# A change to a kernel

A Trainium2 kernel in Tile for eight cores. Each change is traced through the code before it is run; then its result is given, and at the end why.

## The inputs

From the reference program:

~~~python
D_MODEL = 1024
BATCH = 1
SEQ = 2048
DEPTH = 2
N_A = DEPTH // 2
N_B = DEPTH - N_A
RET_HEADS = 4
RET_QK_DIM = D_MODEL // RET_HEADS
RET_V_DIM = 2 * RET_QK_DIM
RET_V_TOTAL = RET_HEADS * RET_V_DIM
RET_CHUNK = 128
A_IN_WIDTH = 2 * D_MODEL + 2 * RET_V_TOTAL
SWA_HEAD_DIM = 64
SWA_Q_HEADS = D_MODEL // SWA_HEAD_DIM
SWA_KV_HEADS = SWA_Q_HEADS // 8
SWA_GROUP = SWA_Q_HEADS // SWA_KV_HEADS
SWA_Q_WIDTH = SWA_Q_HEADS * SWA_HEAD_DIM
KV_WIDTH = SWA_KV_HEADS * SWA_HEAD_DIM
WINDOW = 128
BLOCK = 128
REL_BUCKETS = 32
REL_MAX_DIST = 128
EPS = 1e-6
kernel_name = "yoco_retention_swa_sink_hybrid"
_drawn_inputs = setup_float32
def setup_float32(seed: int = 0) -> dict:
    key = jax.random.key(0)
    ks = jax.random.split(key, 13)
    def nrm(k, shape, scale):
        return jax.random.normal(k, shape, jnp.float32) * scale
    return {
        "x": nrm(ks[0], (BATCH, SEQ, D_MODEL), 1.0),
        "a_norm_g": 1.0 + nrm(ks[1], (N_A, D_MODEL), 0.02),
        "a_w_in": nrm(ks[2], (N_A, D_MODEL, A_IN_WIDTH), D_MODEL ** -0.5),
        "a_w_out": nrm(ks[3], (N_A, RET_V_TOTAL, D_MODEL), RET_V_TOTAL ** -0.5),
        "kv_norm_g": 1.0 + nrm(ks[4], (D_MODEL,), 0.02),
        "w_kv": nrm(ks[5], (D_MODEL, 2 * KV_WIDTH), D_MODEL ** -0.5),
        "k_norm_g": 1.0 + nrm(ks[6], (SWA_HEAD_DIM,), 0.02),
        "rel_bias": nrm(ks[7], (REL_BUCKETS, SWA_Q_HEADS), 0.5),
        "b_norm_g": 1.0 + nrm(ks[8], (N_B, D_MODEL), 0.02),
        "b_w_in": nrm(ks[9], (N_B, D_MODEL, 2 * SWA_Q_WIDTH), D_MODEL ** -0.5),
        "b_q_norm_g": 1.0 + nrm(ks[10], (N_B, SWA_HEAD_DIM), 0.02),
        "b_sinks": nrm(ks[11], (N_B, SWA_Q_HEADS), 1.0),
        "b_w_out": nrm(ks[12], (N_B, SWA_Q_WIDTH, D_MODEL), SWA_Q_WIDTH ** -0.5),
    }
def setup_float32(seed=0):
    import zlib
    import numpy as np
    out = dict(_drawn_inputs(seed))
    spreads = {}
    factors = {'kv_norm_g': 8.0, 'k_norm_g': 8.0, 'b_norm_g': 8.0, 'b_q_norm_g': 8.0, 'b_sinks': 56.228}
    for name, (base, spread) in spreads.items():
        noise = np.random.default_rng([zlib.crc32(name.encode()), seed]).standard_normal(out[name].shape)
        drawn = base * np.exp(spread * noise) if base else spread * noise
        out[name] = __import__('jax').numpy.asarray(drawn.astype(out[name].dtype))
    for name, factor in factors.items():
        out[name] = (out[name] * factor).astype(out[name].dtype)
    return out
def setup_inputs():
    return {k: jnp.asarray(v).astype(jnp.bfloat16) for k, v in setup_float32(0).items()}
~~~

## The kernel

This version passes the check below. Parts that the changes do not touch are left out, as marked.

~~~python
import math
import ml_dtypes
import numpy as np
import concourse.bass as bass
import concourse.tile as tile
from concourse import mybir
from concourse.masks import make_identity
from concourse.libnrt import CoreAddress, get_dma_mask_from_physical, logical_to_physical_core_id
from concourse.kernels.custom_comms.mesh import (
    tile_mesh_allgather_device,
)
BF = mybir.dt.bfloat16
F16 = mybir.dt.float16
F32 = mybir.dt.float32
ALU = mybir.AluOpType
AF = mybir.ActivationFunctionType
AX = mybir.AxisListType
GROUP = [list(range(8))]
# ... lines 19 to 24 stand in the diff
    angle = (1.0 / (np.float32(10000.0) ** np.linspace(0.0, 1.0, 128, dtype=np.float32))).astype(np.float32)
    pos = np.arange(2048, dtype=np.float32)[:, None]
    ang = (pos * angle).astype(np.float32).astype(np.float64)
    cs = np.stack([np.cos(ang), np.sin(ang)], 0)
    cs = cs.reshape(2, 8, 256, 128).transpose(1, 3, 0, 2)
    lg = np.log(1.0 - 2.0 ** (-5.0 - np.arange(4)))
    i = np.arange(256)
    qd = np.exp((i[None, :] + 1 - 128) * lg[:, None])
    ck = cs.astype(np.float16)
    cq = (cs[:, :, None] * qd[None, None, :, None, :]).astype(np.float16)
    pc = np.zeros((8, 128, NPC), np.float32)
    j = np.arange(128)
    for jt in range(2):
        for h in range(4):
            pc[:, :, jt * 4 + h] = np.exp((127 - (j + jt * 128)) * lg[h]) / 16.0
            pc[:, :, 8 + jt * 4 + h] = np.exp((255 - (j + jt * 128)) * lg[h])
    for c in range(8):
        pc[c, :, 16] = np.exp(256 * lg[c // 2])
    pc[0, :, 17] = BIG
    pc[:, 1:, 18] = 1.0
    sscale = [float(np.exp(128 * lg[h]) / 16.0) for h in range(4)]
    tri = (j[:, None] <= i[None, :]).astype(np.float16)
    m = np.arange(384)
    dist = 255 - m
    valid = (dist >= 0) & (dist < 128) & (m < 383)
    d = np.clip(dist, 0, 127)
    df = np.maximum(d, 1).astype(np.float32)
    large = 16 + (np.log(df / np.float32(16)) / np.float32(math.log(8.0)) * np.float32(16)).astype(np.int32)
    bucket = np.where(d < 16, d, np.minimum(large, 31))
    oh = np.zeros((33, 384), np.float32)
    for mm in range(384):
        if valid[mm]:
            oh[bucket[mm], mm] = -1.0
        else:
            oh[32, mm] = 1.0
    return ck, cq, pc, tri, oh.astype(ml_dtypes.bfloat16), sscale
def kernel(tc, ins, outs):
    nc = tc.nc
    x_d = ins["x"][0]
    win_d = ins["a_w_in"][0]
    wout_d = ins["a_w_out"][0]
    wkv_d = ins["w_kv"]
    wb_d = ins["b_w_in"][0]
    wbo_d = ins["b_w_out"][0]
    out_d = outs[0][0]
    ck_np, cq_np, pc_np, tri_np, oh_np, sscale = make_tables()
    ck_c = nc.inline_tensor(ck_np, name="ck_tab")
    cq_c = nc.inline_tensor(cq_np, name="cq_tab")
    pc_c = nc.inline_tensor(pc_np, name="pc_tab")
    tri_c = nc.inline_tensor(tri_np, name="tri_tab")
    oh_c = nc.inline_tensor(oh_np, name="oh_tab")
    flip_c = nc.inline_tensor(np.ascontiguousarray(np.eye(128, dtype=np.float16)[::-1]), name="flip_tab")
    with (
        tc.sbuf_pool(name="c1", bufs=1) as cp,
        tc.sbuf_pool(name="wts", bufs=1) as wp,
        tc.sbuf_pool(name="wk", bufs=1) as sp,
        tc.psum_pool(name="ps", bufs=1) as pp,
        tc.tile_pool(name="dr", bufs=1, space=bass.MemoryType.DRAM) as dp,
    ):
        def mm_ps(shape=(128, 512), dt=F32):
# ... lines 85 to 92 stand in the diff
        for rt in range(2):
            t = cp.tile([128, 1024], BF, name=f"xr{rt}")
            nc.sync.dma_start(out=t[:], in_=x_d[rt * 128:(rt + 1) * 128, :])
            xr.append(t)
        ga = cp.tile([128, 8], BF, name="ga")
        gkv = cp.tile([128, 8], BF, name="gkv")
        gb = cp.tile([128, 8], BF, name="gb")
        ident = cp.tile([128, 128], F16, name="ident")
        with nc.allow_non_contiguous_dma("small vectors"):
            nc.scalar.dma_start(out=ga[:], in_=ins["a_norm_g"][0].rearrange("(k p) -> p k", p=128))
        identb = cp.tile([128, 128], BF, name="identb")
        make_identity(nc, identb[:])
        nc.vector.tensor_copy(ident[:], identb[:])
        wk = []
        for kt in range(8):
            t = wp.tile([128, 1024], BF, name=f"wk{kt}", tag="k2", bufs=11)
            nc.sync.dma_start(out=t[:], in_=win_d[kt * 128:(kt + 1) * 128, 1024:2048])
            wk.append(t)
        def hold(load, after):
            if after is not None:
                tc.add_manual_dep(load.ins, after.ins.name,
                                  mybir.DependencyInfo(mybir.DependencyClass.Sync, mybir.DependencyReason.DATA),
                                  reason="the exchange takes the DMA queues first")
        def wcols(src, lo, after=None):
            t = wtile("w")
            hold(nc.sync.dma_start(out=t[:], in_=src[:, lo:lo + 512].rearrange("(k p) f -> p k f", p=128)), after)
            return t
        def wrows(src, g, after=None):
            t = wtile("w")
            hold(nc.sync.dma_start(out=t[:].rearrange("p a b -> p (a b)").rearrange("p (k f) -> p k f", k=4),
                                   in_=src[g * 512:(g + 1) * 512, :].rearrange("(k p) f -> p k f", p=128)), after)
            return t
        def alltoall(out, in_):
            with tc.collective(replica_groups=GROUP, shared_outs=[out[:]], sems=1) as cc:
                inc = cc.remote_dma_broadcast_einops(out[:], in_[:], remote_sem=cc.sems[0],
                                                     rearrange="R P S F -> S P R F")
                cc.wait_inc(cc.sems[0], inc, acquire=[out[:]])
            return cc.last_trigger
        pid = nc.sync.partition_id()
        ck = cp.tile([128, 2, 256], F16, name="ck")
        nc.sync.dma_start(out=ck[:], in_=ck_c[bass.ds(pid, 1)].rearrange("o p a b -> (o p) a b"))
        pc = cp.tile([128, NPC], F32, name="pc")
        nc.sync.dma_start(out=pc[:], in_=pc_c[bass.ds(pid, 1)].rearrange("o p a -> (o p) a"))
        wv = [wcols(win_d, 2048 + h * 512) for h in range(2)]
        tri = cp.tile([128, 256], F16, name="tri")
        nc.sync.dma_start(out=tri[:], in_=tri_c[:, :])
        relb = cp.tile([33, 16], BF, name="relb")
        nc.vector.memset(relb[:], BIG)
        nc.sync.dma_start(out=relb[0:32, :], in_=ins["rel_bias"][:, :])
        oh = cp.tile([33, 384], BF, name="oh")
        nc.sync.dma_start(out=oh[:], in_=oh_c[:, :])
        wv += [wcols(win_d, 2048 + h * 512) for h in range(2, 4)]
        with nc.allow_non_contiguous_dma("small vectors"):
            nc.sync.dma_start(out=gkv[:], in_=ins["kv_norm_g"][:].rearrange("(k p) -> p k", p=128))
            nc.sync.dma_start(out=gb[:], in_=ins["b_norm_g"][0].rearrange("(k p) -> p k", p=128))
            gq = cp.tile([128, 1], BF, name="gq")
            gk = cp.tile([128, 1], BF, name="gk")
            for hf in range(2):
                nc.sync.dma_start(out=gq[hf * 64:(hf + 1) * 64, :], in_=ins["b_q_norm_g"][0].unsqueeze(1))
                nc.sync.dma_start(out=gk[hf * 64:(hf + 1) * 64, :], in_=ins["k_norm_g"][:].unsqueeze(1))
            snk = cp.tile([128, 16], BF, name="snk")
            nc.sync.dma_start(out=snk[:], in_=ins["b_sinks"][:, :].to_broadcast([128, 16]))
        flip = cp.tile([128, 128], F16, name="flip")
        nc.sync.dma_start(out=flip[:], in_=flip_c[:, :])
        wkv = cp.tile([128, 8, 256], BF, name="wkv")
        nc.sync.dma_start(out=wkv[:], in_=wkv_d.rearrange("(k p) f -> p k f", p=128))
        cq = wp.tile([128, 4, 2, 256], F16, name="cq", tag="f4", bufs=8)
        nc.sync.dma_start(out=cq[:], in_=cq_c[bass.ds(pid, 1)].rearrange("o p h a b -> (o p) h a b"))
        gtb = cp.tile([16, 384], BF, name="gtb")
        gdr = dp.tile([16, 384], BF, name="gdr")
        nb = cp.tile([128, 16, 3, 128], BF, name="nb")
# ... lines 164 to 166 left out
        half = cp.tile([128, 16], F32, name="half")
        nc.gpsimd.memset(half[:], -0.5)
        wz = sp.tile([128, 512], BF, name="sqo", bufs=2)
        nc.vector.memset(wz[:], 0.0)
        wps = mm_ps()
        for k in range(5):
            nc.tensor.matmul(wps[:], wz[:, 0:128], wz[:], start=k == 0, stop=k == 4)
        def rstd_of(ss, n, name, eps=EPS):
            w = ss.shape[1]
            r = sp.tile([128, w], F32, name=name + "r", bufs=4)
            e = sp.tile([128, w], F32, name=name + "e", bufs=4)
            nc.gpsimd.tensor_scalar(e[:], ss[:], 1.0 / n, eps, op0=ALU.mult, op1=ALU.add)
            nc.gpsimd.tensor_tensor(r[:], e[:], half[:, 0:w], op=ALU.pow)
            return r
        def rope(ps, cst, dst):
            pr = sp.tile([128, 2, 256], F16, name="pr", tag="k1", bufs=6)
            nc.scalar.copy(pr[:], ps[:].rearrange("p (a b) -> p a b", a=2))
            t1 = sp.tile([128, 2, 256], F16, name="t1", tag="k1", bufs=6)
            t2 = sp.tile([128, 2, 256], F16, name="t2", tag="k1", bufs=6)
            nc.vector.tensor_tensor(t1[:], pr[:], cst[:, 0:1, :].to_broadcast([128, 2, 256]), op=ALU.mult)
            nc.vector.tensor_tensor(t2[:], pr[:], cst[:, 1:2, :].to_broadcast([128, 2, 256]), op=ALU.mult)
            nc.vector.tensor_tensor(dst[:, 0, :], t1[:, 0, :], t2[:, 1, :], op=ALU.subtract)
            nc.vector.tensor_tensor(dst[:, 1, :], t1[:, 1, :], t2[:, 0, :], op=ALU.add)
        with tc.manual_schedule(engines={mybir.EngineType.PE, mybir.EngineType.DVE}):
            gaf = wp.tile([128, 8, 128], F16, name="gaf", tag="k2", bufs=11)
            nc.vector.tensor_copy(gaf[:], ga[:].unsqueeze(2).to_broadcast([128, 8, 128]))
            xT = wp.tile([128, 8, 256], F16, name="xT", tag="f4", bufs=8)
            for rt in range(2):
                tp = tp_ps(dt=BF)
                for kt in range(8):
                    nc.tensor.transpose(tp[:, kt * 128:(kt + 1) * 128], xr[rt][:, kt * 128:(kt + 1) * 128], identb[:])
                for hf in range(2):
                    nc.vector.tensor_tensor(
                        xT[:, hf * 4:hf * 4 + 4, rt * 128:(rt + 1) * 128],
                        tp[:, hf * 512:(hf + 1) * 512].rearrange("p (k c) -> p k c", k=4),
                        gaf[:, hf * 4:hf * 4 + 4, :], op=ALU.mult)
            rx = []
            epsx = []
            kps = [mm_ps() for _ in range(4)]
            for kt in range(8):
                for h in range(4):
                    wv2 = wk[kt][:, h * 256:(h + 1) * 256].rearrange("p (f two) -> p two f", two=2)
                    for e in range(2):
                        nc.tensor.matmul(kps[h][:, e * 256:(e + 1) * 256], wv2[:, e, :], xT[:, kt, :],
                                         start=(kt == 0 and e == 0), stop=(kt == 7 and e == 1))
            kT = []
            for h in range(4):
                t = cp.tile([128, 2, 256], F16, name=f"kT{h}")
                rope(kps[h], ck[:], t)
                kT.append(t)
            pcs = cp.tile([128, 16], F32, name="pcs")
            pcv = pc[:, 0:16].rearrange("p (a b h) -> p b a h", a=2, b=2)
            psv = pcs[:].rearrange("p (a b h) -> p b a h", a=2, b=2)
            for rt in range(2):
                sq = wp.tile([128, 1024], BF, name="sqs", tag="k2", bufs=11)
                ss = sp.tile([128, 1], F32, name="ss", bufs=4)
                nc.scalar.activation(sq[:], xr[rt][:], AF.Square, accum_out=ss[:])
                ex = cp.tile([128, 1], F32, name=f"ex{rt}")
                nc.gpsimd.tensor_scalar(ex[:], ss[:], 1.0 / 1024.0, EPS, op0=ALU.mult, op1=ALU.add)
                r = cp.tile([128, 1], F32, name=f"rx{rt}")
                nc.gpsimd.tensor_tensor(r[:], ex[:], half[:, 0:1], op=ALU.pow)
                ep = cp.tile([128, 1], F32, name=f"epsx{rt}")
                nc.gpsimd.tensor_scalar(ep[:], ex[:], EPS, None, op0=ALU.mult)
                r2 = cp.tile([128, 1], F32, name=f"r2{rt}")
                nc.vector.reciprocal(r2[:], ex[:])
                nc.vector.tensor_scalar(psv[:, rt], pcv[:, rt], r2[:, 0:1], None, op0=ALU.mult)
# ... lines 233 to 235 left out
        gkvf = cp.tile([128, 8], F32, name="gkvf")
        nc.gpsimd.tensor_copy(gkvf[:], gkv[:])
        for kt in range(8):
            nc.gpsimd.tensor_scalar(wkvs[:, kt, :], wkv[:, kt, :], gkvf[:, kt:kt + 1], None, op0=ALU.mult)
        gbf = cp.tile([128, 8, 128], F16, name="gbf")
        nc.gpsimd.tensor_copy(gbf[:], gb[:].unsqueeze(2).to_broadcast([128, 8, 128]))
        gqf = cp.tile([128, 1], F32, name="gqf")
        nc.gpsimd.tensor_scalar(gqf[:], gq[:], -0.125, None, op0=ALU.mult)
        gkf = cp.tile([128, 1], F32, name="gkf")
        nc.gpsimd.tensor_copy(gkf[:], gk[:])
        vt = [wp.tile([128, 4, 512], F16, name=f"v{rt}", tag="f4", bufs=8) for rt in range(2)]
        krow = [wp.tile([128, 4, 256], F16, name=f"krow{rt}", tag="k2", bufs=11) for rt in range(2)]
        def v_head(h):
            for rt in range(2):
                ps = mm_ps()
                for kt in range(8):
                    nc.tensor.matmul(ps[:], xT[:, kt, rt * 128:(rt + 1) * 128], wv[h][:, kt, :],
                                     start=kt == 0, stop=kt == 7)
                nc.scalar.copy(vt[rt][:, h, :], ps[:])
        st = sp.tile([128, 8, 512], F16, name="S", tag="st", bufs=3)
        def k_rows(h):
            tp = tp_ps((128, 2, 2, 128))
            for rt in range(2):
                for e in range(2):
                    nc.tensor.transpose(tp[:, rt, e, :], kT[h][:, e, rt * 128:(rt + 1) * 128], ident[:])
            for rt in range(2):
                nc.vector.tensor_scalar(krow[rt][:, h, :], tp[:, rt].rearrange("p a b -> p (a b)"),
                                        pcs[:, 8 + rt * 4 + h:9 + rt * 4 + h], None, op0=ALU.mult)
        def s_head(h):
            for e in range(2):
                ps = mm_ps()
# ... lines 267 to 271 left out
        with tc.manual_schedule(engines={mybir.EngineType.PE}):
# ... lines 273 to 290 left out
            rcv = sp.tile([128, 8, 512], F16, name="R", tag="st", bufs=3)
# ... lines 292 to 295 left out
            for h in range(4):
                ps = mm_ps()
                w = wq[h // 2]
                for e in range(2):
                    for kt in range(8):
                        wv2 = w[:, kt, (h % 2) * 256:(h % 2 + 1) * 256].rearrange("p (f two) -> p two f", two=2)
                        nc.tensor.matmul(ps[:, e * 256:(e + 1) * 256], wv2[:, e, :], xT[:, kt, :],
                                         start=(kt == 0 and e == 0), stop=(kt == 7 and e == 1))
                t = cp.tile([128, 2, 256], F16, name=f"qT{h}")
                rope(ps, cq[:, h], t)
                qT.append(t)
            pre = sp.tile([128, 8, 512], F16, name="PRE", tag="st", bufs=3)
            nc.gpsimd.memset(pre[:, 0, :], 0.0)
            nc.vector.tensor_copy(pre[:, 1, :], rcv[:, 0, :])
            for c in range(1, 7):
                scan = nc.vector.scalar_tensor_tensor(pre[:, c + 1, :], pre[:, c, :], pc[:, 16:17], rcv[:, c, :],
                                               op0=ALU.mult, op1=ALU.add)
            sin = sp.tile([128, 8, 512], F16, name="SIN", tag="st", bufs=3)
            alltoall(sin, pre)
        def scores(h):
            ps = mm_ps()
# ... lines 317 to 320 left out
            t = cp.tile([128, 384], F16, name=f"sT{h}")
            nc.vector.scalar_tensor_tensor(t[:, 0:256], ps[:, 0:256], pcs[:, h:h + 1], tri[:], op0=ALU.mult, op1=ALU.mult)
            nc.vector.scalar_tensor_tensor(t[:, 256:384], ps[:, 256:384], pcs[:, 4 + h:5 + h], tri[:, 0:128],
                                           op0=ALU.mult, op1=ALU.mult)
# ... lines 325 to 327 left out
        toe = bass.AP(gap.tensor, gap.offset, [[1, 128], [384, 16], [1, 256]])
        hold(nc.sync.dma_start(out=nb[:, :, 0:2, :].rearrange("p h a b -> p h (a b)"), in_=toe), scan)
        wb = [wcols(wb_d, h * 512) for h in range(4)]
        wbo = [wrows(wbo_d, g) for g in range(2)]
        def w4(t):
            return t[:].rearrange("p a b -> p (a b)").rearrange("p (k f) -> p k f", k=4)
        sg = [wp.tile([128, 4, 512], F16, name=f"sg{rt}", tag="f4", bufs=8) for rt in range(2)]
        def gate_a(h, rt):
            ps = mm_ps()
            for kt in range(8):
                nc.tensor.matmul(ps[:], xT[:, kt, rt * 128:(rt + 1) * 128], wg[h][:, kt, :],
                                 start=kt == 0, stop=kt == 7)
            nc.scalar.activation(sg[rt][:, h, :], ps[:], AF.Silu, scale=rx[rt][:, 0:1])
        ogA = {}
        ogT = [wp.tile([128, 16, 128], F16, name=f"ogT{rt}", tag="f4", bufs=8) for rt in range(2)]
        def ret_mm(rt, h):
            ps = mm_ps()
            if rt == 0:
                nc.tensor.matmul(ps[:], sT[h][:, 0:128], vt[0][:, h, :], start=True, stop=False)
            else:
                nc.tensor.matmul(ps[:], sT[h][:, 128:256], vt[0][:, h, :], start=True, stop=False)
                nc.tensor.matmul(ps[:], sT[h][:, 256:384], vt[1][:, h, :], start=False, stop=False)
            for e in range(2):
                nc.tensor.matmul(ps[:], qT[h][:, e, rt * 128:(rt + 1) * 128], sin[:, h * 2 + e, :],
                                 start=False, stop=e == 1)
            sq = sp.tile([128, 512], BF, name="sqo", bufs=2)
            ss = sp.tile([128, 1], F32, name="sso", bufs=4)
            nc.scalar.activation(sq[:], ps[:], AF.Square, accum_out=ss[:])
            r = rstd_of(ss, 512.0, "ro", epsx[rt][:, 0:1])
            og = sp.tile([128, 512], F16, name="og", tag="k1", bufs=6)
            nc.vector.scalar_tensor_tensor(og[:], ps[:], r[:, 0:1], sg[rt][:, h, :], op0=ALU.mult, op1=ALU.mult)
            ogA[rt, h] = og
        def ret_t(rt, h):
            og = ogA[rt, h]
            tp = tp_ps((128, 512))
            for c in range(4):
                nc.tensor.transpose(tp[:, c * 128:(c + 1) * 128], og[:, c * 128:(c + 1) * 128], ident[:])
            nc.scalar.copy(ogT[rt][:, h * 4:h * 4 + 4, :], tp[:].rearrange("p (k c) -> p k c", k=4))
        x1 = [None, None]
        ssx = [None, None]
        def w_out(rt, n):
# ... lines 369 to 375 stand in the diff
            cs = slice(n * 512, (n + 1) * 512)
            nc.vector.tensor_tensor(x1[rt][:, cs], y[:], xr[rt][:, cs], op=ALU.add)
            sq = sp.tile([128, 512], BF, name="sqo", bufs=2)
            nc.scalar.activation(sq[:], x1[rt][:, cs], AF.Square, accum_out=ssx[rt][n][:])
        kbuf = cp.tile([128, 4, 128], F16, name="kbuf")
        vbuf = cp.tile([128, 4, 2, 65], F16, name="vbuf")
        nc.gpsimd.memset(vbuf[:, :, :, 64:65], 2.0)
        nc.gpsimd.memset(kbuf[:, 2, 0:1], 0.0)
        hb = cp.tile([128, 256], F16, name="hb")
# ... lines 385 to 422 stand in the diff
                nc.scalar.copy(vbuf[:, 3, :, 0:64], vv)
# ... lines 424 to 439 stand in the diff
            else:
# ... lines 441 to 495 stand in the diff
            for t2 in range(2):
                t = tg * 2 + t2
# ... lines 498 to 534 stand in the diff
                    c = g * 2 + t2
# ... lines 536 to 557 stand in the diff
            oall, recv = gather["out"][rt * 2 + n], gather["cc"].sems[rt * 2 + n]
            dst = out_d.rearrange("(r t p) f -> p r t f", r=8, t=2)[:, :, rt, n * 512:(n + 1) * 512]
            for arm in tc.SwitchCoreId([mybir.EngineType.Pool, mybir.EngineType.SP], n=128):
                r = arm.logical % 8
                root = arm.logical - r
                phys = [logical_to_physical_core_id(root + k, arm.node_id_4) for k in range(8)]
                masks = [get_dma_mask_from_physical(p, phys[0]) for p in phys]
                to = CoreAddress.from_physical(phys[0])
                gather["cc"].remote_dma(oall[:, r, :], ob[:], remote_sem=recv, pid=to.pnc, routing_id=to.rid,
                                        dma_engine_mask=masks[r])
                if r == 0:
# ... lines 569 to 666 stand in the diff
                scores(h)
                gate_a(h, 0)
            for h in range(4):
                ret_mm(1, h)
            for h in range(4):
                ret_t(1, h)
                ret_mm(0, h)
            w_out(1, 0)
            ret_t(0, 0)
            ret_t(0, 1)
            ret_t(0, 2)
# ... lines 678 to 696 stand in the diff
~~~

## The check

Each version is built for the chip and then run in the instruction-level simulator with its race detector on. The run must end, and the outputs must be finite and agree with the reference within bounds. A version can fail by a data race, a semaphore race, a deadlock, NaN or inf, wrong values, a read of memory that it has not written, or a refusal by the build. The simulator fills memory that was never written with NaN and refuses most reads of bytes that still belong to an earlier tile. Tile gives a tile its slot at its first write; tiles of one tag take their slots in the order in which the code first writes them, while other ready work may be reordered; a deadlock over slots is found when the kernel is built. The race detector takes semaphore waits and drains, with what follows from them, as order. Queue order serves between TensorE's matmuls and transposes, except in the row-tile case below; on another engine it does not order a compute instruction's write after an earlier compute instruction's read, whatever the distance. It also counts as data races, when nothing orders them, two engines on one PSUM bank and 32-partition quadrant, reads included; two matmuls from different row tiles of one tiling mode into one bank and quadrant; and two Pool instructions in which different Q7 cores both read or both write the same 16 partitions, the cores being counted from each operand's start partition. A wait on an engine's compute instruction covers its earlier compute instructions. Most reads of SBUF or PSUM bytes last written under another tensor's name are refused, padding included.

## Change 1, to the kernel above

~~~diff
--- before.py
+++ after.py
@@ -19,6 +19,19 @@
 EPS = 1e-6
 BIG = 1e30
 NPC = 19
+ORDER = """
+QA10 KV1 KVV1 NX KS1 QB10 QA11 XN QS10 NT0 QR10 XK QB11 XB KV0 KP1 KN1 QP10 QS11 KT1 QA00 QR11 QP11 QB00
+KVV0 KS0 KP0 KE1 QN10 QN11 QA01 KN0 QT1 QS00 RAW00 KT0 QR00 QE1* KE0 QB01 HALO AS0 RAW01 QS01 AS1 TT00 QP00
+GA11 EX00 TT01 EX01 GB11 TT03 TT02 QR01 EX03 TT11 EX02 TT12 TH11 AS2 EX11 QP01 EX12 GA10 TT10 AT0 TT13 QN00
+AS3 TT20 GB10 TT22 EX13 EX10 QN01 TT21 TT23 EX20 PT0* EX21 ST11 QT0 AT1 TH10 EX22 QE0 TT30 EX23 HIN PT1*
+GA00 TT32 EX32 AS4 ST10 AT2 EX30 TT31 TT33 AV0 GB00 TT40 ON0 EX31 TT42 AS5 EX33 EX40 TT43 OG0 PT2* TT41 TT51
+AV1 AT3 GA01 ON1 AO0 EX43 TH00 TT50 PT3 OG1 AV2 EX42 GB01 EX41 EX51 OT0 AO1 AT4 ON2 ST00 TT52 EX50 TH01 TT53
+AV3 OT1 ON3 B100 OG2 ST01 AS6 EX52 PT4* AO2 B101 TT60 EX53 OG3 TT61 AS7 AV4 TT63 TT62 OT2 EX60 AO3 B102 AT5
+EX61 B110 ON4 OT3 EX63 TT70 EX62 OG4 TT71 TT72 TT73 EX70 PT5 B103 AT6 B111 EX71 EX72 AV5 EX73 OB10 ON5 AT7
+B112 PT6* AV6 B113 ON6 SD10 AO4 OG5 PT7* AV7 AO5 OT4 B010 OB11 OT5 OG6 ON7 AO6 OG7* SD11 B011 AO7 OT6* B012
+OT7* B013 OB01 B000 B001 B002 B003 SD01 OB00 SD00
+"""
+BANKS = {"q10": 1, "q11": 2, "q00": 0, "q01": 1, "g10": 1, "g11": 2, "g00": 2, "g01": 0, "b10": 2, "b11": 0, "b00": 2, "b01": 0}
 def input_shard_spec():
     return {"x": (None, ("core_a", "core_b", "hbm"), None)}
 def make_tables():
@@ -85,8 +98,8 @@
             return pp.tile(list(shape), dt, name="mm", bufs=4)
         def tp_ps(shape=(128, 1024), dt=F16):
             return pp.tile(list(shape), dt, name="tp", bufs=2)
-        def y_ps():
-            return pp.tile([128, 512], F32, name="yp", bufs=2)
+        def y_ps(tag):
+            return pp.tile([128, 512], F32, name=tag, bufs=1)
         def wtile(name):
             return wp.tile([128, 8, 512], BF, name=name, tag="w", bufs=7)
         xr = []
@@ -369,7 +382,7 @@
             if n == 0:
                 x1[rt] = wp.tile([128, 1024], F32, name=f"x1_{rt}", tag="f4", bufs=8)
                 ssx[rt] = [sp.tile([128, 1], F32, name=f"ssx{k}", bufs=2) for k in range(2)]
-            y = y_ps()
+            y = y_ps(("ya", "yb")[n])
             for k in range(16):
                 nc.tensor.matmul(y[:], ogT[rt][:, k, :], w4(wo[k // 4])[:, k % 4, n * 512:(n + 1) * 512],
                                  start=k == 0, stop=k == 15)
@@ -385,38 +398,58 @@
         nc.gpsimd.memset(hb[:, 0:1], 0.0)
         xbT = [None, None]
         xkT = [None, None]
-        xns = [None, None]
-        kvs = [None, None]
-        kns = [None, None]
-        def norm_x(rt):
+        live = {}
+        def bank(name):
+            tag = BANKS[name]
+            return mm_ps() if tag == 0 else y_ps(("ya", "yb")[tag - 1])
+        def copy_on(vec, out, in_):
+            if vec:
+                nc.vector.tensor_copy(out, in_)
+            else:
+                nc.scalar.copy(out, in_)
+        def NX(vec):
             ss = sp.tile([128, 1], F32, name="ss", bufs=4)
-            nc.gpsimd.tensor_tensor(ss[:], ssx[rt][0][:], ssx[rt][1][:], op=ALU.add)
-            r = rstd_of(ss, 1024.0, "ra")
+            nc.gpsimd.tensor_tensor(ss[:], ssx[0][0][:], ssx[0][1][:], op=ALU.add)
+            live["nx"] = rstd_of(ss, 1024.0, "ra")
+        def XN(vec, rt=0):
             xn = wp.tile([128, 1024], F16, name="xn", tag="k2", bufs=11)
             for n in range(2):
                 nc.vector.tensor_scalar(xn[:, n * 512:(n + 1) * 512], x1[rt][:, n * 512:(n + 1) * 512],
-                                        r[:, 0:1], None, op0=ALU.mult)
-            xns[rt] = xn
-        def norm_t(rt):
+                                        live["nx"][:, 0:1], None, op0=ALU.mult)
+            live["xn"] = xn
+        def NT(vec, rt):
             tp = tp_ps()
             for kt in range(8):
-                nc.tensor.transpose(tp[:, kt * 128:(kt + 1) * 128], xns[rt][:, kt * 128:(kt + 1) * 128], ident[:])
-            tpv = tp[:].rearrange("p (k c) -> p k c", k=8)
-            xb = cp.tile([128, 8, 128], F16, name=f"xbT{rt}")
-            nc.vector.tensor_tensor(xb[:], tpv, gbf[:], op=ALU.mult)
-            xk = wp.tile([128, 8, 128], F16, name="xkT", tag="k2", bufs=11)
-            nc.scalar.copy(xk[:], tpv)
-            xbT[rt] = xb
-            xkT[rt] = xk
-        def kv_mm(rt):
+                nc.tensor.transpose(tp[:, kt * 128:(kt + 1) * 128], live["xn"][:, kt * 128:(kt + 1) * 128], ident[:])
+            live["nt"] = tp[:].rearrange("p (k c) -> p k c", k=8)
+        def XB(vec, rt=0):
+            xbT[rt] = cp.tile([128, 8, 128], F16, name=f"xbT{rt}")
+            nc.vector.tensor_tensor(xbT[rt][:], live["nt"], gbf[:], op=ALU.mult)
+        def XK(vec, rt=0):
+            xkT[rt] = wp.tile([128, 8, 128], F16, name="xkT", tag="k2", bufs=11)
+            copy_on(vec, xkT[rt][:], live["nt"])
+        def norm1():
+            ss = sp.tile([128, 1], F32, name="ss", bufs=4)
+            nc.gpsimd.tensor_tensor(ss[:], ssx[1][0][:], ssx[1][1][:], op=ALU.add)
+            live["nx"] = rstd_of(ss, 1024.0, "ra")
+            XN(0, 1)
+            NT(0, 1)
+            XB(0, 1)
+            XK(0, 1)
+        def KV(vec, rt):
             ps = mm_ps()
             for kt in range(8):
                 nc.tensor.matmul(ps[:, 0:256], xkT[rt][:, kt, :], wkvs[:, kt, :], start=kt == 0, stop=kt == 7)
+            live["kv", rt] = ps
+        def KS(vec, rt):
             sqk = sp.tile([128, 128], BF, name="sqk", bufs=2)
             ssk = sp.tile([128, 2], F32, name="ssk", bufs=2)
             for g in range(2):
-                nc.scalar.activation(sqk[:, g * 64:(g + 1) * 64], ps[:, g * 64:(g + 1) * 64], AF.Square,
+                nc.scalar.activation(sqk[:, g * 64:(g + 1) * 64], live["kv", rt][:, g * 64:(g + 1) * 64], AF.Square,
                                      accum_out=ssk[:, g:g + 1])
+            live["ks", rt] = ssk
+        def KVV(vec, rt):
+            ps = live["kv", rt]
             vv = ps[:, 128:256].rearrange("p (g d) -> p g d", g=2)
             if rt == 1:
                 nc.scalar.activation(hb[:, 128:256], ps[:, 128:256], AF.Copy, scale=pc[:, 18:19])
@@ -424,16 +457,21 @@
             else:
                 nc.scalar.copy(vbuf[:, 0, :, 0:64], vv)
                 nc.scalar.activation(vbuf[:, 2, :, 0:64], vv, AF.Copy, scale=pc[:, 18:19])
-            kvs[rt] = (ps, rstd_of(ssk, 64.0, "rk"))
-        def k_n(rt):
-            ps, rk = kvs[rt]
+        def KP(vec, rt):
+            live["kp", rt] = rstd_of(live["ks", rt], 64.0, "rk")
+        def KN(vec, rt):
+            ps, rk = live["kv", rt], live["kp", rt]
             kn = sp.tile([128, 128], F16, name="kn", bufs=2)
             for g in range(2):
-                nc.vector.tensor_scalar(kn[:, g * 64:(g + 1) * 64], ps[:, g * 64:(g + 1) * 64], rk[:, g:g + 1], None, op0=ALU.mult)
-            kns[rt] = kn
-        def k_t(rt):
+                nc.vector.tensor_scalar(kn[:, g * 64:(g + 1) * 64], ps[:, g * 64:(g + 1) * 64], rk[:, g:g + 1], None,
+                                        op0=ALU.mult)
+            live["kn", rt] = kn
+        def KT(vec, rt):
             tk = tp_ps((128, 128))
-            nc.tensor.transpose(tk[:], kns[rt][:], ident[:])
+            nc.tensor.transpose(tk[:], live["kn", rt][:], ident[:])
+            live["kt", rt] = tk
+        def KE(vec, rt):
+            tk = live["kt", rt]
             if rt == 1:
                 nc.vector.tensor_scalar(hb[:, 1:128], tk[:, 1:128], gkf[:, 0:1], None, op0=ALU.mult)
                 nc.vector.tensor_scalar(kbuf[:, 3, :], tk[:], gkf[:, 0:1], None, op0=ALU.mult)
@@ -441,55 +479,74 @@
                 nc.vector.tensor_scalar(kbuf[:, 2, 1:128], tk[:, 1:128], gkf[:, 0:1], None, op0=ALU.mult)
                 nc.vector.tensor_scalar(kbuf[:, 0, :], tk[:], gkf[:, 0:1], None, op0=ALU.mult)
         hall = wp.tile([128, 8, 256], F16, name="hall", tag="f4", bufs=8)
-        def halo():
+        def HALO(vec):
             tile_mesh_allgather_device(tc, hall[:], hb[:], "R p f -> S p R f", replica_groups=GROUP)
+        def HIN(vec):
             nc.gpsimd.tensor_copy(kbuf[:, 1, :], hall[:, bass.ds(prev, 1), 0:128].rearrange("p o f -> p (o f)"))
             nc.gpsimd.tensor_copy(vbuf[:, 1, :, 0:64],
                                   hall[:, bass.ds(prev, 1), 128:256].rearrange("p o (g d) -> p (o g) d", g=2))
-        qps = {}
         qns = [None, None]
         qTb = [None, None]
         sgb = [None, None]
-        def q_mm(rt, n):
-            ps = mm_ps() if rt == 1 else y_ps()
-            for kt in range(8):
-                nc.tensor.matmul(ps[:], xbT[rt][:, kt, :], wb[n][:, kt, :], start=kt == 0, stop=kt == 7)
+        def proj(kind, rt, n, w, k0):
+            if k0 == 0:
+                live[kind, rt, n] = bank(f"{kind}{rt}{n}")
+            ps = live[kind, rt, n]
+            for kt in range(k0, k0 + 4):
+                nc.tensor.matmul(ps[:], xbT[rt][:, kt, :], wb[w][:, kt, :], start=kt == 0, stop=kt == 7)
+        def QA(vec, rt, n):
+            proj("q", rt, n, n, 0)
+        def QB(vec, rt, n):
+            proj("q", rt, n, n, 4)
+        def GA(vec, rt, n):
+            proj("g", rt, n, 2 + n, 0)
+        def GB(vec, rt, n):
+            proj("g", rt, n, 2 + n, 4)
+        def QS(vec, rt, n):
             sq = sp.tile([128, 512], BF, name="sqo", bufs=2)
-            nc.scalar.activation(sq[:], ps[:], AF.Square)
+            nc.scalar.activation(sq[:], live["q", rt, n][:], AF.Square)
+            live["qs", rt, n] = sq
+        def QR(vec, rt, n):
             ssq = sp.tile([128, 8], F32, name="ssq", bufs=2)
-            nc.vector.tensor_reduce(ssq[:], sq[:].rearrange("p (h d) -> p h d", h=8), axis=AX.X, op=ALU.add)
-            qps[rt, n] = (ps, rstd_of(ssq, 64.0, "rq"))
-        def q_n(rt, n):
-            ps, rq = qps[rt, n]
-            if n == 0:
+            nc.vector.tensor_reduce(ssq[:], live["qs", rt, n][:].rearrange("p (h d) -> p h d", h=8), axis=AX.X,
+                                    op=ALU.add)
+            live["qr", rt, n] = ssq
+        def QP(vec, rt, n):
+            live["qp", rt, n] = rstd_of(live["qr", rt, n], 64.0, "rq")
+        def RAW(vec, rt, n):
+            raw = sp.tile([128, 512], F16, name="qraw", tag="k1", bufs=6)
+            copy_on(vec, raw[:], live["q", rt, n][:])
+            live["raw", rt, n] = raw
+        def QN(vec, rt, n):
+            ps = live.get(("raw", rt, n), live["q", rt, n])
+            if qns[rt] is None:
                 qns[rt] = wp.tile([128, 8, 2, 64], F16, name="qn", tag="k2", bufs=11)
             nc.vector.tensor_tensor(qns[rt][:, :, n, :], ps[:].rearrange("p (h d) -> p h d", h=8),
-                                    rq[:].unsqueeze(2).to_broadcast([128, 8, 64]), op=ALU.mult)
-        def q_t(rt):
+                                    live["qp", rt, n][:].unsqueeze(2).to_broadcast([128, 8, 64]), op=ALU.mult)
+        def QT(vec, rt):
             tp = tp_ps()
             for t in range(8):
                 nc.tensor.transpose(tp[:, t * 128:(t + 1) * 128], qns[rt][:, t].rearrange("p a d -> p (a d)"), flip[:])
+            live["qt", rt] = tp
+        def QE(vec, rt):
             q = wp.tile([128, 8, 128], F16, name="qTb", tag="k2", bufs=11)
-            nc.vector.tensor_scalar(q[:], tp[:].rearrange("p (k c) -> p k c", k=8), gqf[:, 0:1], None, op0=ALU.mult)
+            tp = live["qt", rt][:].rearrange("p (k c) -> p k c", k=8)
+            if vec:
+                nc.scalar.activation(q[:], tp, AF.Copy, scale=gqf[:, 0:1])
+            else:
+                nc.vector.tensor_scalar(q[:], tp, gqf[:, 0:1], None, op0=ALU.mult)
             qTb[rt] = q
-        gps = {}
-        def gate_mm(rt, n, k0=0, k1=8):
-            if k0 == 0:
-                gps[rt, n] = mm_ps() if rt == 1 else y_ps()
-            for kt in range(k0, k1):
-                nc.tensor.matmul(gps[rt, n][:], xbT[rt][:, kt, :], wb[2 + n][:, kt, :], start=kt == 0, stop=kt == 7)
-        def gate_s(rt, n):
-            if n == 0:
+        def TH(vec, rt, n):
+            th = sp.tile([128, 512], F16, name="th", tag="k1", bufs=6)
+            nc.scalar.activation(th[:], live["g", rt, n][:], AF.Tanh, scale=0.5)
+            live["th", rt, n] = th
+        def ST(vec, rt, n):
+            if sgb[rt] is None:
                 sgb[rt] = wp.tile([128, 1024], F16, name="sgb", tag="k2", bufs=11)
-            th = sp.tile([128, 512], F16, name="th", tag="k1", bufs=6)
-            nc.scalar.activation(th[:], gps[rt, n][:], AF.Tanh, scale=0.5)
-            nc.vector.scalar_tensor_tensor(sgb[rt][:, n * 512:(n + 1) * 512], th[:], 1.0, gps[rt, n][:],
-                                           op0=ALU.add, op1=ALU.mult)
-        p_s = {}
-        pT_s = {}
-        ogB = {}
+            nc.vector.scalar_tensor_tensor(sgb[rt][:, n * 512:(n + 1) * 512], live["th", rt, n][:], 1.0,
+                                           live["g", rt, n][:], op0=ALU.add, op1=ALU.mult)
         oTB = {}
-        def a_s(i):
+        def AS(vec, i):
             rt, tg = 1 - i // 4, i % 4
             pss = [mm_ps() for _ in range(2)]
             ks = 2 if rt == 1 else 0
@@ -498,37 +555,40 @@
                 for g in range(2):
                     nc.tensor.matmul(pss[g][:, t2 * 256:(t2 + 1) * 256], qTb[rt][g * 64:(g + 1) * 64, t, :],
                                      kbuf[g * 64:(g + 1) * 64, ks:ks + 2, :], start=True, stop=True)
-            nm = sp.tile([128, 4], F32, name="nm", bufs=3)
-            for t2 in range(2):
-                for g in range(2):
-                    h = g * 8 + tg * 2 + t2
-                    c = g * 2 + t2
-                    s = sp.tile([128, 256], F32, name="sc", bufs=5)
-                    nc.vector.tensor_tensor_reduce(
-                        s[:], pss[g][:, t2 * 256:(t2 + 1) * 256],
-                        nb[:, h, 1 - rt:3 - rt, :].rearrange("p a b -> p (a b)"), 1.0, BIG,
-                        ALU.add, ALU.min, nm[:, c:c + 1])
-                    p = sp.tile([128, 256], F16, name="pe", bufs=12)
-                    nc.scalar.activation(p[:], s[:], AF.Exp, bias=nm[:, c:c + 1], scale=-1.0)
-                    p_s[i, c] = p
-        def a_t(i):
+            live["as", i] = pss
+            live["nm", i] = sp.tile([128, 4], F32, name="nm", bufs=3)
+        def TT(vec, i, k):
+            rt, tg = 1 - i // 4, i % 4
+            t2, g = k // 2, k % 2
+            h, c = g * 8 + tg * 2 + t2, g * 2 + t2
+            s = sp.tile([128, 256], F32, name="sc", bufs=5)
+            nc.vector.tensor_tensor_reduce(
+                s[:], live["as", i][g][:, t2 * 256:(t2 + 1) * 256],
+                nb[:, h, 1 - rt:3 - rt, :].rearrange("p a b -> p (a b)"), 1.0, BIG,
+                ALU.add, ALU.min, live["nm", i][:, c:c + 1])
+            live["tt", i, k] = s
+        def EX(vec, i, k):
+            c = (k % 2) * 2 + k // 2
+            p = sp.tile([128, 256], F16, name="pe", bufs=12)
+            nc.scalar.activation(p[:], live["tt", i, k][:], AF.Exp, bias=live["nm", i][:, c:c + 1], scale=-1.0)
+            live["ex", i, c] = p
+        def AT(vec, i):
             pT = tp_ps((128, 4, 2, 128))
             for t2 in range(2):
                 for g in range(2):
                     c = g * 2 + t2
                     for kt in range(2):
-                        nc.tensor.transpose(pT[:, c, kt, :], p_s[i, c][:, kt * 128:(kt + 1) * 128], flip[:])
+                        nc.tensor.transpose(pT[:, c, kt, :], live["ex", i, c][:, kt * 128:(kt + 1) * 128], flip[:])
+            live["at", i] = pT
+        def PT(vec, i):
             pTs = wp.tile([128, 4, 2, 128], F16, name="pTs", tag="k2", bufs=11)
-            if i in (0, 2, 5, 7):
-                nc.vector.tensor_copy(pTs[:], pT[:])
-            else:
-                nc.scalar.copy(pTs[:], pT[:])
-            pT_s[i] = pTs
-        def a_v(i):
-            rt, tg = 1 - i // 4, i % 4
-            pTs = pT_s[i]
+            copy_on(not vec, pTs[:], live["at", i][:])
+            live["pt", i] = pTs
+        def AV(vec, i):
+            rt = 1 - i // 4
+            pTs = live["pt", i]
             ks = 2 if rt == 1 else 0
-            po = y_ps()
+            po = y_ps("ya")
             pov = po[:, 0:260].rearrange("p (c d) -> p c d", c=4)
             for g in range(2):
                 for t2 in range(2):
@@ -536,22 +596,30 @@
                     for kt in range(2):
                         nc.tensor.matmul(pov[:, c, :], pTs[:, c, kt, :], vbuf[:, ks + kt, g, :],
                                          start=kt == 0, stop=kt == 1)
+            live["av", i] = pov
+        def ON(vec, i):
+            pov = live["av", i]
             rd = sp.tile([128, 4], F32, name="rd", bufs=2)
             nc.vector.reciprocal(rd[:], pov[:, :, 64])
             on = sp.tile([128, 4, 64], F16, name="on", bufs=2)
             nc.vector.tensor_tensor(on[:], pov[:, :, 0:64], rd[:].unsqueeze(2).to_broadcast([128, 4, 64]), op=ALU.mult)
+            live["on", i] = on
+        def OG(vec, i):
+            rt, tg = 1 - i // 4, i % 4
             og = sp.tile([128, 2, 128], F16, name="ogb", bufs=2)
-            nc.vector.tensor_tensor(og[:].rearrange("p a b -> p (a b)").rearrange("p (a b) -> p a b", a=2),
-                                    on[:].rearrange("p (g t) d -> p g (t d)", g=2),
-                                    sgb[rt][:].rearrange("p (g f) -> p g f", g=2)[:, :, tg * 128:(tg + 1) * 128],
-                                    op=ALU.mult)
-            ogB[i] = og
-        def a_o(i):
+            (nc.vector if vec else nc.gpsimd).tensor_tensor(
+                og[:].rearrange("p a b -> p (a b)").rearrange("p (a b) -> p a b", a=2),
+                live["on", i][:].rearrange("p (g t) d -> p g (t d)", g=2),
+                sgb[rt][:].rearrange("p (g f) -> p g f", g=2)[:, :, tg * 128:(tg + 1) * 128], op=ALU.mult)
+            live["og", i] = og
+        def AO(vec, i):
             tp = tp_ps((128, 2, 128))
             for g in range(2):
-                nc.tensor.transpose(tp[:, g, :], ogB[i][:, g, :], ident[:])
+                nc.tensor.transpose(tp[:, g, :], live["og", i][:, g, :], ident[:])
+            live["ao", i] = tp
+        def OT(vec, i):
             oT = sp.tile([128, 2, 128], F16, name="oTb", bufs=8)
-            nc.scalar.copy(oT[:], tp[:])
+            copy_on(vec, oT[:], live["ao", i][:])
             oTB[i] = oT
         gather = {}
         def send(rt, n, ob):
@@ -569,98 +637,29 @@
                     gather["cc"].wait_inc(recv, sum(bin(m).count("1") for m in masks), acquire=[oall[:]])
                     nc.sync.dma_start(out=dst, in_=oall[:])
         acc = {}
-        def b_mm(rt, n, tgs):
-            if tgs[0] == 0:
-                acc[rt, n] = mm_ps() if rt == 0 else y_ps()
-            ps = acc[rt, n]
-            for tg in tgs:
-                for g in range(2):
-                    nc.tensor.matmul(ps[:], oTB[(1 - rt) * 4 + tg][:, g, :], w4(wbo[g])[:, tg, n * 512:(n + 1) * 512],
-                                     start=tg == 0 and g == 0, stop=tg == 3 and g == 1)
-        def b_out(rt, n):
+        def B(vec, rt, n, tg):
+            if tg == 0:
+                acc[rt, n] = bank(f"b{rt}{n}")
+            for g in range(2):
+                nc.tensor.matmul(acc[rt, n][:], oTB[(1 - rt) * 4 + tg][:, g, :],
+                                 w4(wbo[g])[:, tg, n * 512:(n + 1) * 512],
+                                 start=tg == 0 and g == 0, stop=tg == 3 and g == 1)
+        def OB(vec, rt, n):
             ob = sp.tile([128, 512], BF, name="ob", tag="k1", bufs=6)
             nc.vector.tensor_tensor(ob[:], acc[rt, n][:], x1[rt][:, n * 512:(n + 1) * 512], op=ALU.add)
-            send(rt, n, ob)
-        def tail_stages():
-            for q4 in range(4):
-                nc.vector.tensor_scalar(nb[:, q4 * 4:q4 * 4 + 4, 2, 1:128], nb[:, q4 * 4:q4 * 4 + 4, 0, 1:128],
-                                        pc[:, 17:18], None, op0=ALU.add)
-            for hk in (0, 2):
-                nc.vector.tensor_scalar(nb[:, :, hk, 0], snk[:], -1.0, None, op0=ALU.mult)
-            norm_x(0)
-            norm_t(0)
-            q_n(1, 0)
-            gate_mm(1, 0)
-            gate_s(1, 0)
-            kv_mm(0)
-            q_n(1, 1)
-            q_mm(0, 0)
-            k_n(0)
-            q_t(1)
-            q_mm(0, 1)
-            k_t(0)
-            gate_mm(1, 1, 0, 4)
-            q_n(0, 0)
-            a_s(0)
-            gate_mm(1, 1, 4, 8)
-            gate_s(1, 1)
-            q_n(0, 1)
-            a_s(1)
-            q_t(0)
-            a_t(0)
-            a_s(2)
-            gate_mm(0, 0, 0, 4)
-            a_t(1)
-            a_s(3)
-            gate_mm(0, 0, 4, 8)
-            a_v(0)
-            gate_s(0, 0)
-            a_t(2)
-            a_s(4)
-            gate_mm(0, 1, 0, 4)
-            a_v(1)
-            a_o(0)
-            a_t(3)
-            a_s(5)
-            gate_mm(0, 1, 4, 8)
-            a_v(2)
-            gate_s(0, 1)
-            a_o(1)
-            a_t(4)
-            a_s(6)
-            b_mm(1, 0, (0,))
-            a_v(3)
-            b_mm(1, 0, (1,))
-            a_o(2)
-            a_t(5)
-            a_s(7)
-            b_mm(1, 0, (2,))
-            a_v(4)
-            a_o(3)
-            a_t(6)
-            b_mm(1, 0, (3,))
-            b_out(1, 0)
-            a_v(5)
-            b_mm(1, 1, (0, 1))
-            a_o(4)
-            a_t(7)
-            b_mm(1, 1, (2, 3))
-            b_out(1, 1)
-            a_v(6)
-            b_mm(0, 0, (0,))
-            b_mm(0, 1, (0,))
-            a_o(5)
-            a_v(7)
-            b_mm(0, 0, (1,))
-            b_mm(0, 1, (1,))
-            a_o(6)
-            b_mm(0, 0, (2,))
-            a_o(7)
-            b_mm(0, 1, (2,))
-            b_mm(0, 0, (3,))
-            b_out(0, 0)
-            b_mm(0, 1, (3,))
-            b_out(0, 1)
+            live["ob", rt, n] = ob
+        def SD(vec, rt, n):
+            send(rt, n, live["ob", rt, n])
+        stages = dict(NX=NX, XN=XN, NT=NT, XB=XB, XK=XK, KV=KV, KS=KS, KVV=KVV, KP=KP, KN=KN, KT=KT, KE=KE,
+                      HALO=HALO, HIN=HIN, QA=QA, QB=QB, GA=GA, GB=GB, QS=QS, QR=QR, QP=QP, RAW=RAW, QN=QN, QT=QT,
+                      QE=QE, TH=TH, ST=ST, AS=AS, TT=TT, EX=EX, AT=AT, PT=PT, AV=AV, ON=ON, OG=OG, AO=AO, OT=OT,
+                      B=B, OB=OB, SD=SD)
+        def run(names):
+            for name in names:
+                base = name.rstrip("*")
+                kind = base.rstrip("0123456789")
+                stages[kind](name.endswith("*"), *[int(d) for d in base[len(kind):]])
+        early, late = ORDER.split("HALO")
         with tc.manual_schedule(engines={mybir.EngineType.PE}):
             for h in range(4):
                 gate_a(h, 1)
@@ -678,19 +677,16 @@
             w_out(1, 1)
             ret_t(0, 3)
             w_out(0, 0)
-            norm_x(1)
-            norm_t(1)
+            norm1()
             w_out(0, 1)
-            kv_mm(1)
-            q_mm(1, 0)
-            q_mm(1, 1)
-            k_n(1)
-            k_t(1)
-            halo()
-        with tc.manual_schedule(engines={mybir.EngineType.PE, mybir.EngineType.DVE}):
+        with tc.manual_schedule(engines={mybir.EngineType.PE, mybir.EngineType.DVE, mybir.EngineType.Activation}):
+            warm = sp.tile([128, 1], F32, name="warm", bufs=1)
+            nc.scalar.activation(warm[:], half[:, 0:1], AF.Exp)
+            run(early.split())
+            HALO(0)
             oalls = [sp.tile([128, 8, 512], BF, name=f"oall{k}", tag="st", bufs=3) for k in range(3)]
             oalls.append(wtile("oall3"))
             gather["out"] = oalls
             with tc.collective(replica_groups=GROUP, shared_outs=[o[:] for o in oalls], sems=4) as cc:
                 gather["cc"] = cc
-                tail_stages()
+                run(late.split())
~~~

### Trace

1. Hunks in order.
 - Top: adds `ORDER`, a list of stage names, and `BANKS`, which maps projections to PSUM tags.
 - `y_ps`: one tag `yp` with `bufs=2` becomes tags `ya` and `yb` with `bufs=1` each.
 - `w_out`: half n takes `("ya", "yb")[n]`.
 - Norm, KV and K functions are split into stages NX..KE, joined through `live`.
 - HALO keeps the all-gather; HIN takes the two Pool copies into `kbuf` and `vbuf`.
 - Projections, norms and gates are split into QA..ST, and RAW adds a tile of tag `k1`.
 - `a_s`, `a_t`, `a_v` and `a_o` are split into AS, TT, EX, AT, PT, AV, ON, OG, AO, OT.
 - `b_mm` and `b_out` become B, OB, SD. `tail_stages()` is removed, and `run` with a name parser is added.
 - The final section puts Activation under manual order, adds `warm`, and runs `early`, HALO, `late`.

2. PSUM space. Tags are `mm` 4, `tp` 2, `ya` 1, `yb` 1, which makes 8 banks of 2 KiB. `tp` holds [128, 1024] F16, or 2048 bytes. The total equals the eight banks per partition that the Trainium skill's PSUM page gives, as `yp` with two buffers did.

3. Parser. `QE1*` gives base `QE1`, kind `QE`, digits [1], vec True. `KVV1` gives kind `KVV`, `B100` gives `B` with (1,0,0), and `TT40` gives `TT` with (4,0). `ORDER.split("HALO")` cuts one occurrence into two parts. Every kind has an entry in `stages`, so names resolve.

4. Can the `mm` slots deadlock, now that PE, DVE and ACT all follow text order? It is enough that a new tile comes after the last reader of the tile whose slot it takes.
 - First trips: KV1, KV0, QA00 and QA01 fill four slots. AS0 needs two. KV1's readers KVV1, KS1, KN1 and KV0's readers KVV0, KS0, KN0 all precede it.
 - AS1 needs q00 and q01. `QS00 RAW00` and `RAW01 QS01` precede it, and QN00 and QN01 read `raw` through `live.get`.
 - Middle: AS2 follows TT00, TT01, TT03, TT02. AS3 follows TT11, TT12, TT10, TT13. AS4 follows TT20, TT22, TT21, TT23. AS5 follows TT30, TT32, TT31, TT33. GA01 follows all TT4x.
 - Last: AS6 follows TT50..TT53 and TH01, ST01. B110 follows all TT6x, and B010 follows TT7x. No allocation precedes a release that it needs.

5. `ya` and `yb`, one slot each.
 - `ya`: w_out(1,0), w_out(0,0), QA10, GA10 (after QS10 and QN10), AV0 (after TH10 and ST10), then each AV after the preceding ON. AV1 follows ON0, AV4 follows ON3, and AV7 follows ON6.
 - `yb`: w_out(1,1), w_out(0,1), QA11, GA11 (after QS11 and QN11), GA00 (after TH11 and ST11), B100 (after TH00 and ST00), B000 (after OB10). All chains close.

6. `tp`, two slots. The order is NT0, KT1, QT1, KT0, AT0, QT0, AT1, AT2, AT3, AO0, AO1, AT4, AO2, AO3, AT5, AT6, AT7, AO4..AO7. It is enough that each follows the evacuation of the tile two earlier. QT1 follows XK and XB; KT0 follows KE1; AT0 follows `QE1*`; AT1 follows `PT0*`; AO1 follows PT3 for AT3, or OT0 for AO0, and AT4 follows both. AT5 follows OT2, AT7 follows PT5, AO6 follows OT4, AO7 follows OT5. This closes too.

7. SBUF rings.
 - `sc`, 5 slots: the largest live set is four, for example TT10, TT13, TT20, TT22 before EX13, and TT70..TT73 less those already exponentiated.
 - `nm`, 3 slots: TT40 writes the fourth after all EX1x, and TT51 writes the next after EX23.
 - `on`, 2 slots: ON2 follows OG0, and ON7 follows OG5. `ogb`, 2 slots: OG6 follows AO4, and OG7 follows AO5.
 - `ssq`, 2 slots: QR00 follows QP10.

8. Data producers of the new stages. XN reads `live["nx"]` after NX, with norm1's use already issued. AS0 reads `kbuf[:, 2:4]`, written by KE1, KE0 and the memset. AS4 reads `kbuf[:, 0:2]` after KE0 and HIN. B(rt, n, tg) reads `oTB[(1 - rt) * 4 + tg]`; B102 follows OT2 and B010 follows OT4. `OG` on Pool reads `on` and `sgb`, both SBUF, so the Pool ban on PSUM is respected.

9. Removed block. `tail_stages()` opened with writes, not only stage calls:
 `nc.vector.tensor_scalar(nb[:, q4 * 4:q4 * 4 + 4, 2, 1:128], nb[..., 0, 1:128], pc[:, 17:18], ...)` and
 `nc.vector.tensor_scalar(nb[:, :, hk, 0], snk[:], -1.0, ...)` for hk 0 and 2.
 Does any added line restate them? No stage NX..SD writes `nb`, nor does anything in the final hunk: `norm1()`, `warm`, the runs and HALO. `snk` loses its printed reader as well.

10. Who else writes `nb`? The printed load is `out=nb[:, :, 0:2, :]`, which fills slots 0 and 1. `nb` is [128, 16, 3, 128], so slot 2 of all 16 heads loses both printed producers: 127 columns from the first statement and column 0 from the second. Lines 164 to 166 and 325 to 327 are not shown; both versions share them, and the passing code still produced slot 2 in the removed lines.

11. Who reads slot 2? TT takes `nb[:, h, 1 - rt:3 - rt, :]`.
 - For i = 0, rt = 1, the slice is 0:2. Column 0 of slot 0 now keeps the Toeplitz value instead of `-snk`, a finite error in the sinks.
 - For i = 4, rt = 0, the slice is 1:3. TT40 has t2 = 0, g = 0, h = 0 and reads `nb[:, 0, 1:3, :]`; its second 128 columns are unwritten. TT41..TT73 repeat this for the other heads. It happens on every core, since `rt` is a row tile.
 The read is certain on every schedule. If it were let through, the NaN fill would go through EX into the outputs.

12. `warm` reads `half`, written by a Pool memset, and `SD` order keeps semaphore index `rt * 2 + n`, one per send. Neither adds a fault.

13. Weighing. No slot cycle was found, so the build is expected to get past its deadlock search. The rt = 1 sink error shows only in the final comparison, whereas TT40's read of unwritten `nb` slot 2 is met during the run. The forecast is a failure on a read of never-written memory, with NaN in the outputs as the nearest alternative form.

Verdict before the run: it reads memory that it has not written, or goes out of bounds (chance of passing: 3 in 100).

### Result

The version read memory that it had not written, or went out of bounds.

~~~text
concourse.bass_interp.WorkerFailure: Worker process crashed during simulation: 1 (exit code 1), 2 (exit code 1), 3 (exit code 1), 4 (exit code 1), 5 (exit code 1), 7 (exit code 1), 8 (exit code 1)
Worker 1 raised RuntimeError: Attempt to read data for sbuf tensor nb_178 (id: 37) accessed memory that's partially uninitialized
(The other workers' errors are in this exception's `raised`, and on stderr.)
~~~

## Trying a fix

Steps 9 to 11 found this fault. The message's `nb_178` is `nb`, and "partially uninitialized" fits TT40's read of `nb[:, 0, 1:3, :]`, where only slot 1 has a printed producer. Both removed writes must return ahead of TT00; the `snk` write also restores the sinks.

~~~diff
--- before.py
+++ after.py
@@ -685,4 +685,9 @@
             run(early.split())
             HALO(0)
+            for q4 in range(4):
+                nc.vector.tensor_scalar(nb[:, q4 * 4:q4 * 4 + 4, 2, 1:128], nb[:, q4 * 4:q4 * 4 + 4, 0, 1:128],
+                                        pc[:, 17:18], None, op0=ALU.add)
+            for hk in (0, 2):
+                nc.vector.tensor_scalar(nb[:, :, hk, 0], snk[:], -1.0, None, op0=ALU.mult)
             oalls = [sp.tile([128, 8, 512], BF, name=f"oall{k}", tag="st", bufs=3) for k in range(3)]
             oalls.append(wtile("oall3"))
~~~

Slot 2 gets columns 1 to 127 from four writes and column 0 from the `snk` write, which also puts the sinks into slot 0. All six stand after HALO and before AS0, so DVE text order puts them ahead of every TT. Their inputs come from loads that wait on nothing later, and no tile is added. A recount of the rings of steps 4 to 7 closes; the remaining risk is a fault in the new stage order hidden by the crash. Chance of passing: 87 in 100.

The patched version passed the check.

The pass confirms that the two statements were all that the check missed; the patched version was not run on a chip. The patch cures the fault and keeps the whole stage order.

"Both removed writes must return ahead of TT00" is too strict: only the `hk` = 0 write has to precede TT00, since slot 2 is first read by TT40. The `q4` loop and `hk` = 2 could stand anywhere after the load of `nb` and before TT40 in DVE order.

## Why change 1 failed

The rule, from the check, is that bytes never written may as a rule not be read by a VectorE instruction such as TT's `tensor_tensor_reduce`. Before the change the two statements opened `tail_stages()`, so the manual DVE order put them ahead of every score stage. The change removed them with that function, and no other line writes slot 2, which TT40 reads.

On a chip the failing version adds leftover SBUF bytes to the scores of row tile 0 and omits the sinks, so results would be harmed (not run).

The trace in hindsight. The forecast was right. Steps 9 to 11 decided it: the removed writes, the two-block load, the `1:3` slice.

Step 7 is false at "TT40 writes the fourth after all EX1x". TT40 writes the fifth `nm` tile, i = 4, which needs the slot of i = 1. TT30 writes the fourth and needs EX00 to EX03, all of which stand before it in `ORDER`, so the ring still closes.

Steps 4 and 5 misplace QA01. `BANKS` has `"q01": 1`, so QA01 takes `ya` and not `mm`. Step 4 is therefore false at "KV1, KV0, QA00 and QA01 fill four slots" and at "AS1 needs q00 and q01": AS0 takes the fourth slot and that of KV1, and AS1 takes those of KV0 and QA00, whose readers all stand before it. Step 5 leaves QA01 out of the `ya` list between QA10 and GA10. QS10 and QN10 stand before QA01, and RAW01 and QS01 stand before GA10, so both chains still close.

Step 10 set aside left-out lines; the message confirms that they do not fill the block. The pass of the patched version shows that the slot orders of steps 4 to 7 cause no failure in the check. The second fault of step 11, the sink column of slot 0, is absent there: `hk` = 0 writes it.

To carry over. When a driver function is dissolved into a list of named stages, check each plain statement in it that was no stage call, and follow every buffer it wrote to a remaining writer for each slice later read.
